# A change to a kernel

A Trainium2 kernel in raw Bass. Each change is traced through the code before it is run; then its result is given, and at the end why.

## The inputs

From the reference program:

~~~python
D_MODEL = 1024
BATCH = 1
SEQ = 256
DEPTH = 1
DEC_BATCH = 8
DEC_SEQ = 1
PAST_LEN = 2048
PAGE_SIZE = 128
A_WIDTH = D_MODEL // 2
A_HEADS = 8
A_HEAD_DIM = A_WIDTH // A_HEADS
B_WIDTH = D_MODEL - A_WIDTH
B_GROUPS = 8
MIX_WIDTH = A_WIDTH + B_WIDTH
IN_WIDTH = 2 * A_WIDTH + 3 * B_WIDTH
CHUNK = 128
CONV_W = 3
N_MEM = 256
X_HEADS = 4
X_HEAD_DIM = D_MODEL // X_HEADS
N_EXPERTS = 32
TOP_K = 4
D_EXPERT = D_MODEL
SWIGLU_LIMIT = 7.0
SWIGLU_ALPHA = 1.702
MOE_BLOCK = 128
EPS = 1e-5
kernel_name = "hybrid_spatialgate_shortconv_memxattn_moe_step"
_drawn_inputs = setup_inputs
def setup_inputs(seed: int = 0) -> dict:
    key = jax.random.key(seed)
    ks = jax.random.split(key, 32)
    f32 = jnp.float32
    nrm = lambda k, shape, s: jax.random.normal(k, shape, f32) * s
    gain = lambda k, shape: 1.0 + 0.05 * jax.random.normal(k, shape, f32)
    return {
        "x_prompt": nrm(ks[0], (BATCH, SEQ, D_MODEL), 1.0),
        "x_sample": nrm(ks[1], (DEC_BATCH, DEC_SEQ, D_MODEL), 1.0),
        "mem_prompt": nrm(ks[2], (BATCH, N_MEM, D_MODEL), 1.0),
        "cache_mem_k": nrm(ks[3], (DEPTH, DEC_BATCH, N_MEM, X_HEADS, X_HEAD_DIM), 1.0),
        "cache_mem_v": nrm(ks[4], (DEPTH, DEC_BATCH, N_MEM, X_HEADS, X_HEAD_DIM), 1.0),
        "state_conv": nrm(ks[5], (DEPTH, DEC_BATCH, CONV_W - 1, B_WIDTH), 1.0),
        "g_mix": gain(ks[6], (DEPTH, D_MODEL)),
        "w_in": nrm(ks[7], (DEPTH, D_MODEL, IN_WIDTH), D_MODEL ** -0.5),
        "g_v": gain(ks[8], (DEPTH, A_HEADS, A_HEAD_DIM)),
        "w_spatial": nrm(ks[9], (DEPTH, A_HEADS, CHUNK, CHUNK), CHUNK ** -0.5),
        "b_spatial": gain(ks[10], (DEPTH, A_HEADS, CHUNK)),
        "w_conv": nrm(ks[11], (DEPTH, CONV_W, B_WIDTH), CONV_W ** -0.5),
        "w_out": nrm(ks[12], (DEPTH, MIX_WIDTH, D_MODEL), MIX_WIDTH ** -0.5),
        "g_xattn": gain(ks[13], (DEPTH, D_MODEL)),
        "g_mem": gain(ks[14], (DEPTH, D_MODEL)),
        "w_q": nrm(ks[15], (DEPTH, D_MODEL, D_MODEL), D_MODEL ** -0.5),
        "w_k": nrm(ks[16], (DEPTH, D_MODEL, D_MODEL), D_MODEL ** -0.5),
        "w_v": nrm(ks[17], (DEPTH, D_MODEL, D_MODEL), D_MODEL ** -0.5),
        "w_xo": nrm(ks[18], (DEPTH, D_MODEL, D_MODEL), D_MODEL ** -0.5),
        "g_moe": gain(ks[19], (DEPTH, D_MODEL)),
        "w_router": nrm(ks[20], (DEPTH, D_MODEL, N_EXPERTS), D_MODEL ** -0.5),
        "b_router": nrm(ks[21], (DEPTH, N_EXPERTS), 0.01),
        "w_gate_up": nrm(ks[22], (DEPTH, N_EXPERTS, D_MODEL, 2 * D_EXPERT), D_MODEL ** -0.5),
        "b_gate_up": nrm(ks[23], (DEPTH, N_EXPERTS, 2 * D_EXPERT), 0.02),
        "w_down": nrm(ks[24], (DEPTH, N_EXPERTS, D_EXPERT, D_MODEL), D_EXPERT ** -0.5),
        "b_down": nrm(ks[25], (DEPTH, N_EXPERTS, D_MODEL), 0.02),
        "g_final": gain(ks[26], (D_MODEL,)),
    }
def setup_inputs(seed=0):
    import zlib
    import numpy as np
    out = dict(_drawn_inputs(seed))
    spreads = {}
    factors = {'g_xattn': 4.064, 'b_gate_up': 6.075, 'b_down': 7.036, 'b_router': 3.082}
    for name, (base, spread) in spreads.items():
        noise = np.random.default_rng([zlib.crc32(name.encode()), seed]).standard_normal(out[name].shape)
        drawn = base * np.exp(spread * noise) if base else spread * noise
        out[name] = __import__('jax').numpy.asarray(drawn.astype(out[name].dtype))
    for name, factor in factors.items():
        out[name] = (out[name] * factor).astype(out[name].dtype)
    return out
~~~

## The kernel

This version passes the check below. Parts that the changes do not touch are left out, as marked.

~~~python
from contextlib import ExitStack
import numpy as np
import concourse.bass as bass
from concourse import mybir
from concourse.alu_op_type import AluOpType as ALU
ACT = mybir.ActivationFunctionType
F32 = mybir.dt.float32
I32 = mybir.dt.int32
AX = mybir.AxisListType
P = 128
D = 1024
KT = D // P
NP_ = 256
NS = 8
T = NP_ + NS
TT = 3
NMEM = 256
HEADS = 4
NE = 32
TOPK = 4
SLOTS = 64
RING = 12
SLOT = 2048
UNITS = 6
RING_UNITS = 8
STEP_AT = [4, 10, 16, 22]
ROWS_GU = 2
ROWS_DN = 4
EPS = 1e-5
LIMIT = 7.0
ALPHA = 1.702
PARAM_WIDTH = [("g_mix", 8), ("g_xattn", 8), ("g_mem", 8), ("g_moe", 8), ("g_final", 8), ("g_v", 4),
               ("w_conv", 12), ("w00", 4), ("state", 64), ("b_sp", 512), ("router", 256), ("b_router", 32),
               ("b_gu", 512)]
PARAM_AT = {}
# ... lines 36 to 39 left out
NPARAM = _at
NGAIN = PARAM_AT["g_v"][0]
IN_CHUNKS = [2, 3, 0, 1, 4, 5, 8, 9, 6, 7]
FRONT_CHUNKS = ([("w_k", c) for c in range(4)] + [("w_v", c) for c in range(4)]
# ... lines 44 to 46 left out
NF = len(FRONT_CHUNKS)
CHUNK_AT = {key: n for n, key in enumerate(FRONT_CHUNKS)}
FIRST_PARTS = [(0, 2), (2, 4), (4, 8)]
GROUPS = ([("k", 0), ("k", 1), ("k", 2), "mem_ssq"] + [("k", m) for m in range(3, 8)]
# ... lines 51 to 60 left out
G = {name: n for n, name in enumerate(GROUPS)}
NG = len(GROUPS)
CONSTS = 10
LOGITS = NE + 8
NO_LOGIT = 1e30
FIRST_BANK = 6
LAST_PARTS = [(0, 2), (2, 4), (4, 6), (6, 7), (7, 8)]
ARENA = 23280
KEPT = 3 * D
LAST_BANK = 5
FINAL_BANKS = (0, 1, 2, 3, 4, 6, 7, 5)
Y_PARTS = [(0, 2), (2, 4), (4, 6), (6, 7), (7, 8)]
def build(nc, x_t, mem_t, w_k, w_v, w_in, w_out, w_q, w_xo, kc, vc, w_gu, w_dn, params, ws_t,
          b_down, y_t, mk_t, mv, conv_p, conv_s, chunk_v):
    front_dram = {"w_k": w_k, "w_v": w_v, "w_in": w_in, "w_out": w_out, "w_q": w_q, "w_xo": w_xo,
                  "kc": kc, "vc": vc}
    with ExitStack() as ctx:
        def sb(name, shape, dt=F32):
            return ctx.enter_context(nc.sbuf_tensor(name, shape, dt))
        def sem(name):
            return ctx.enter_context(nc.semaphore(name))
        ring = sb("ring", [P, RING, SLOT])
        resid = sb("resid", [P, KT, T])
# ... lines 84 to 86 left out
        before = sb("before", [P, P])
# ... lines 88 to 97 left out
        rstd = sb("rstd", [P, 2, T])
# ... lines 99 to 102 left out
        def view(at, *shape):
            n = int(np.prod(shape))
            v = arena[:, at:at + n]
            if len(shape) == 2:
                v = v.rearrange("p (a b) -> p a b", a=shape[0])
            elif len(shape) == 3:
                v = v.rearrange("p (a b c) -> p a b c", a=shape[0], b=shape[1])
            elif len(shape) == 4:
                v = v.rearrange("p (a b c d) -> p a b c d", a=shape[0], b=shape[1], c=shape[2])
            return v
# ... lines 113 to 116 left out
        at = 20 * T
# ... lines 118 to 165 left out
        at = 20 * T
# ... lines 167 to 173 left out
        at = last_at + D
# ... lines 175 to 180 left out
        y_hot = view(0, 2, D)
        tb = view(2 * D, KT, 2 * SLOTS)
        sig = view(3 * D, KT, SLOTS)
        hid = [view(3 * D + KT * SLOTS, KT, SLOTS), hid_odd]
# ... lines 185 to 187 left out
        g_hot = par[:, mix_at:mix_at + 2 * T].rearrange("p (a t) -> p a t", a=2)
        ps = ctx.enter_context(nc.psum_tensor("ps", [P, 8, 512], F32))
        def bank(name):
            return ps[:, G[name] % 8, :]
        def par_of(name):
            a, b = PARAM_AT[name]
            return par[:, a:b]
# ... lines 195 to 212 left out
        y_stored = sem("y_stored")
# ... lines 214 to 220 left out
        sq_ready = sem("sq_ready")
# ... lines 222 to 262 left out
        gu_copied = sem("gu_copied")
# ... lines 264 to 270 left out
        d_done = sem("d_done")
        y_left = sem("y_left")
        y_right = sem("y_right")
        side_filled = sem("side_filled")
        side_copied = sem("side_copied")
        c_filled = sem("c_filled")
        c_added = sem("c_added")
        final_ssq = sem("final_ssq")
        y_done = sem("y_done")
        rstd_spread = sem("rstd_spread")
        ga_filled = sem("ga_filled")
        ga_copied = sem("ga_copied")
        half_used = sem("half_used")
        kept_in = sem("kept_in")
        half_landed = [sem(f"half_landed{n}") for n in range(RING_UNITS)]
        first_copied = sem("first_copied")
        last_landed = [sem(f"last_landed{n}") for n in range(len(LAST_PARTS))]
        block = ctx.enter_context(nc.Block())
        def front_free(eng, n):
            kind, c = FRONT_CHUNKS[n]
            if kind == "kc" and c < NS - 1:
                eng.wait_ge(kc_used, c + 1)
            elif kind == "vc" and c < NS - 1:
                eng.wait_ge(vc_used, c + 1)
            else:
                last = {"w_k": ("k", 2 * c + 1), "w_v": ("v", c, 1), "w_in": ("in", 2 * c + 1),
                        "w_out": ("out", 2 * c + 1), "w_q": ("q", 2 * c + 1), "w_xo": ("xo", 2 * c + 1),
                        "kc": "sS", "vc": "oS"}[kind]
                eng.wait_ge(grp, G[last] + 1)
        def unit_buffer(n):
            if n < 2:
                return arena[:, unit_at[n]:unit_at[n] + 2 * SLOT]
            s = (NF + 2 * (n - 2)) % RING
            return ring[:, s:s + 2, :].rearrange("p a n -> p (a n)")
        def columns(t, first):
            pairs = t[:].rearrange("p a (q c) -> p a q c", c=2)
            return pairs[:, :, bass.ds(first, 1), :].rearrange("p a q c -> p a (q c)")
        def hot(t):
            return t[:].rearrange("p a (e s) -> p a e s", e=2)
        @block.sync
        def _(sp):
            def last_rows():
                return w_gu[NE - 1, KT - 2:KT].rearrange("k p n -> (k p) n").rearrange("(p j) n -> p (j n)", j=ROWS_GU)
            for part, (k, k_end) in enumerate(FIRST_PARTS):
                sp.dma_start(mem_raw[:, k:k_end, :], mem_t[:, k:k_end, :]).then_inc(mem_in[part], 16)
                sp.dma_start(ring[:, 0, 256 * k:256 * k_end], w_k[0, :, 256 * k:256 * k_end]).then_inc(
                    landed[0] if part == 2 else part_landed[part], 16)
            for n, (kind, c) in enumerate(FRONT_CHUNKS):
                if n == 2:
                    sp.dma_start(resid[:], x_t).then_inc(x_in, 16)
                if n == 0:
                    continue
                if (kind, c) == ("kc", 0):
                    sp.dma_start(kept[:], last_rows()[:, 2 * SLOT - KEPT:]).then_inc(kept_in, 16)
                if n >= RING:
                    front_free(sp, n - RING)
                sp.dma_start(ring[:, n % RING, :], front_dram[kind][c]).then_inc(landed[n % RING], 16)
            def gate_up(expert, number, u):
                n = number % RING_UNITS
                rows = w_gu[bass.ds(expert, 1), 2 * u:2 * u + 2].rearrange("a k p n -> (a k p) n")
                src = rows.rearrange("(p j) n -> p (j n)", j=ROWS_GU)
                sp.dma_start(unit_buffer(n), src).then_inc(unit_landed[n], 16)
            def down_rows(expert, u):
                rows = w_dn[bass.ds(expert, 1), 4 * u:4 * u + 4].rearrange("a k p n -> (a k p) n")
                return rows.rearrange("(p j) n -> p (j n)", j=ROWS_DN)
            def down(expert, number, u):
                n = number % RING_UNITS
                sp.dma_start(unit_buffer(n), down_rows(expert, u)).then_inc(unit_landed[n], 16)
            def first_units(n):
                if n == 0:
                    sp.wait_ge(grp, G["sS"] + 1)
                    sp.wait_ge(mix_stored, 48)
                elif n == 1:
                    sp.wait_ge(grp, G[("o", 7)] + 1)
                    sp.wait_ge(kv_stored, 32)
                else:
                    front_free(sp, NF - RING + 2 * (n - 2))
                    front_free(sp, NF - RING + 2 * (n - 2) + 1)
                gate_up(n // 4, n, n % 4)
            def unit_free(e, n):
                if n == 0:
                    sp.wait_ge(w_used, e * 4 - 1)
                elif n == 1:
                    sp.wait_ge(d_done, e - 1)
                elif n == 5:
                    sp.wait_ge(gu_done, e + 1)
                else:
                    sp.wait_ge(w_used, e * 4 + n - 2)
            def step(e, i, expert, next_expert, units=range(UNITS)):
                for n in units:
                    unit_free(e, n)
                    if n < 4:
                        gate_up(next_expert, STEP_AT[i] + n, n)
                    else:
                        down(expert, STEP_AT[i] + n, n - 4)
            for n in (0, 2, 3, 4, 5, 1, 6, 7):
                first_units(n)
            def rows_of(number):
                if number < 10:
                    return down_rows(0, number - 8)
                if number < 14:
                    rows = w_gu[2, 2 * (number - 10):2 * (number - 10) + 2].rearrange("k p n -> (k p) n")
                    return rows.rearrange("(p j) n -> p (j n)", j=ROWS_GU)
                return down_rows(1, number - 14)
            for n in range(RING_UNITS):
                for part in range(2):
# ... lines 377 to 382 left out
                    half = slice(SLOT * part, SLOT * part + SLOT)
                    sp.dma_start(unit_buffer(n)[:, half], rows_of(RING_UNITS + n)[:, half]).then_inc(
                        unit_landed[n] if part else half_landed[n], 16)
            for e in range(2, 4):
# ... lines 387 to 403 left out
                        step(again * NE + NE - 4 + i, i, NE - 4 + i, NE - 3 + i, range(UNITS if i < 2 else 3))
            last_step = turns * 4 + 2
            unit_free(last_step, 3)
            n = (STEP_AT[2] + 3) % RING_UNITS
            sp.dma_start(unit_buffer(n)[:, 0:2 * SLOT - KEPT], last_rows()[:, 0:2 * SLOT - KEPT]).then_inc(unit_landed[n], 16)
            step(last_step, 2, NE - 2, NE - 1, range(4, UNITS))
            for part, (k, k_end) in enumerate(LAST_PARTS):
                if k == 0:
                    sp.wait_ge(w_used, turns * 16 + 11)
                elif k == 4:
                    sp.wait_ge(d_done, turns * 4 + 2)
                u = k // 4
                columns_of = slice(D * (k % 4), D * (k % 4) + D * (k_end - k))
                sp.dma_start(unit_buffer((STEP_AT[3] + u) % RING_UNITS)[:, columns_of],
                             down_rows(NE - 1, u)[:, columns_of]).then_inc(last_landed[part], 16)
            for m, m_end in Y_PARTS:
                sp.wait_ge(y_done, m_end)
                sp.dma_start(y_t[:, m:m_end, :], resid[:, m:m_end, :]).then_inc(y_stored, 16)
            sp.wait_ge(y_stored, 16 * len(Y_PARTS))
            sp.wait_ge(kv_stored, 32)
            sp.wait_ge(mix_stored, 48)
        @block.gpsimd
        def _(pool):
            counts = {}
            def step(ins, s=pool_step):
                counts[s.name] = counts.get(s.name, 0) + 1
                ins.then_inc(s, 1)
                pool.wait_ge(s, counts[s.name])
# ... lines 432 to 468 left out
            def build_w(first, number):
                nc.gpsimd.tensor_tensor(hot(w_hot), hot(p_hot), columns(gate, first).unsqueeze(3).to_broadcast([P, TT, 2, SLOTS]),
                                        ALU.mult).then_inc(w_built, 1)
                pool.wait_ge(w_built, number)
                nc.gpsimd.tensor_tensor(columns(rank, first), columns(rank, first),
                                        sixty4[:].unsqueeze(1).to_broadcast([P, TT, 2]), ALU.subtract).then_inc(rank_cut, 1)
                pool.wait_ge(rank_cut, number)
# ... lines 476 to 489 left out
        def _(act):
# ... lines 491 to 493 left out
            def emptied_by(name):
                act.wait_ge(emptied, G[name] + 1)
            def root(name, v, mean_of=D):
                act.wait_ge(grp, G[name] + 1)
                ins = nc.scalar.activation(v, bank(name)[:, 0:v.shape[-1]], ACT.Sqrt, bias=eps[:], scale=1.0 / mean_of)
                ins.then_inc(std_ready, 1)
# ... lines 500 to 567 left out
            for n in range(6):
# ... lines 569 to 572 left out
                nc.scalar.activation(h_tok[n // 2][0:rows, 512 * (n % 2):512 * (n % 2) + 512], bank(("htok", n))[0:rows],
                                     ACT.Copy, scale=rstd_tok[0:rows, n // 2:n // 2 + 1]).then_inc(tok_copied, 1)
            act.wait_ge(ex_in, 1)
            nc.scalar.activation(ex[:], ex[:], ACT.Exp).then_inc(ex_out, 1)
            act.wait_ge(late_zero, 3)
            act.dma_start(y_hot[0:NE, 1, :], b_down).then_inc(bdn_in, 16)
            act.wait_ge(iters_ready, 2)
            end = act.value_load(iters[0:1, 0:1], min_val=8, max_val=40)
            turns = act.value_load(iters[0:1, 1:2], min_val=7, max_val=39)
            act.wait_ge(emptied, NG)
            def copy_gate_up():
                nc.scalar.activation(gu_sb.rearrange("p (a b) -> p a b", a=2), ps[:, 0:2, :], ACT.Copy).then_inc(gu_copied, 1)
            def copy_gathered(tile, half):
                nc.scalar.activation(xg[tile][:, 4 * half:4 * half + 4, :], ps[:, 5, :].rearrange("p (a b) -> p a b", a=4),
                                     ACT.Copy).then_inc(side_copied, 1)
            def sigmoid(e):
                act.wait_ge(g_ready, e + 1)
                nc.scalar.activation(sig[:], tb[:, :, 0:SLOTS], ACT.Sigmoid, scale=ALPHA).then_inc(sig_ready, 1)
            def four_experts(it, final):
                for i in range(4):
                    e, pair, nxt = it * 4 + i, it * 2 + i // 2, 1 - i // 2
                    pos = pair * 3 + 2 * (i % 2)
                    if i % 2 == 0:
                        act.wait_ge(side_filled, pos + 2)
                        nc.scalar.activation(g_hot[:, i // 2, :], ps[:, 5, 0:T], ACT.Copy).then_inc(side_copied, 1)
                        pos = pos + 1
                    if i % 2 and not final or i == 1:
                        act.wait_ge(side_filled, pos + 2)
                        copy_gathered(nxt, 1)
                    if not (final and i == 3):
                        sigmoid(e)
                    if not (final and i >= 2):
                        act.wait_ge(gu_done, e + 2)
                        act.wait_ge(t_done, e + 1)
                        copy_gate_up()
                        if i % 2 == 0:
                            act.wait_ge(side_filled, pos + 2)
                            copy_gathered(nxt, 0)
                    if final and i == 2:
                        act.wait_ge(gu_done, e + 2)
                        act.wait_ge(t_done, e + 1)
                        copy_gate_up()
                        sigmoid(e + 1)
                    act.wait_ge(d_done, e + 1)
                    row = SLOTS * (i % 2)
                    if final and i == 3:
                        for part in range(2):
                            at = 256 * part
                            nc.scalar.activation(y_hot[row:row + 64, 1, at:at + 256], ps[0:64, LAST_BANK, at:at + 256],
                                                 ACT.Copy).then_inc(y_left, 1)
                        continue
                    nc.scalar.activation(y_hot[row:row + 64, i // 2, 0:512], ps[0:64, 4, :], ACT.Copy).then_inc(y_left, 1)
            act.wait_ge(gu_done, 1)
            nc.scalar.activation(gu_sb.rearrange("p (a b) -> p a b", a=2), ps[:, FIRST_BANK:FIRST_BANK + 2, :],
                                 ACT.Copy).then_inc(first_copied, 1)
            with act.Fori(0, turns) as it:
                four_experts(it, False)
            four_experts(turns, True)
            nc.scalar.activation(warm[:], eps[:], ACT.Sqrt)
            for m in range(KT):
                act.wait_ge(c_added, end * 16 + m + 2)
                nc.scalar.activation(h_fm[:, m, :], resid[:, m, :], ACT.Square).then_inc(sq_ready, 1)
            act.wait_ge(final_ssq, 1)
            nc.scalar.activation(rstd[:, 0, 0:T // 4], ps[:, 0, 0:T // 4], ACT.Sqrt, bias=eps[:],
                                 scale=1.0 / D).then_inc(std_ready, 1)
        @block.vector
        def _(dve):
            for credit in (t_read, c_added, y_right):
                dve.sem_inc(credit, 1)
            TTN, TS, STT = nc.vector.tensor_tensor, nc.vector.tensor_scalar, nc.vector.scalar_tensor_tensor
            copy = nc.vector.tensor_copy
            steps = [0]
            def link(ins):
                steps[0] += 1
                ins.then_inc(dve_step, 1)
                dve.wait_ge(dve_step, steps[0])
            def filled(name, width=512):
                dve.wait_ge(grp, G[name] + 1)
                return bank(name)[:, 0:width]
            def bc(v, axis, shape):
                return v.unsqueeze(axis).to_broadcast(shape)
            def add_squares(src, m, first_square):
                if m == 0:
                    return
                dve.wait_ge(sq_ready, first_square + m)
                a = src[:, 0, :] if m == 1 else ssum[:, 0:T]
                ins = TTN(ssum[:, 0:T], a, src[:, m, :], ALU.add)
                if m < KT - 1:
                    link(ins)
                else:
                    ins.then_inc(sum_ready, 1)
            def inverse(n, v):
                dve.wait_ge(std_ready, n)
                nc.vector.reciprocal(v, v).then_inc(rstd_ready, 1)
                dve.wait_ge(rstd_ready, n)
            def build_p(pair):
                slots = slot_no[:].unsqueeze(1).unsqueeze(1).to_broadcast([P, TT, 2, SLOTS])
                ranks = columns(rank, pair).unsqueeze(3).to_broadcast([P, TT, 2, SLOTS])
                TTN(hot(p_hot), slots, ranks, ALU.is_equal).then_inc(p_built, 1)
            dve.wait_ge(gains_in, 16)
            for k in range(KT):
                dve.wait_ge(mem_in[min(k // 2, 2)], 16)
                TS(mem[:, k, :], mem_raw[:, k, :], par_of("g_mem")[:, k:k + 1], None, ALU.mult).then_inc(mem_ready, 1)
            dve.wait_ge(sq_ready, 2)
            nc.vector.tensor_reduce(ssum[:, 0:NMEM], sq[:, :, 0:NMEM].rearrange("p k t -> p t k"), AX.X,
                                    ALU.add).then_inc(sum_ready, 1)
            dve.wait_ge(x_in, 16)
            for k in range(KT):
                TS(h_fm[:, k, :], resid[:, k, :], par_of("g_mix")[:, k:k + 1], None, ALU.mult).then_inc(h_ready, 1)
            inverse(1, rstd[:, 0, 0:NMEM + 2])
            def mem_key(m):
                TTN(k_fm[:, m, :], filled(("k", m), NMEM), rstd[:, 0, 0:NMEM], ALU.mult).then_inc(emptied, 2 if m == 3 else 1)
# ... lines 685 to 699 left out
            def projected(m, n=1):
                TTN(proj[:, m, :], filled(("in", m), T), rstd[:, n, :], ALU.mult).then_inc(emptied, 1)
# ... lines 702 to 764 left out
            def normalise(n):
                dve.wait_ge(s_exp, n + 1)
                link(nc.vector.reciprocal(att_s[:, 2 * n:2 * n + 2], att_s[:, 2 * n:2 * n + 2]))
                for hh in range(2):
                    v = probs[:, n % 2, 2 * (n // 2) + hh, :]
                    TS(v, v, att_s[:, 2 * n + hh:2 * n + hh + 1], None, ALU.mult).then_inc(
                        emptied if hh else dve_step, 1)
                steps[0] += 1
# ... lines 773 to 782 left out
            def copy_probs(h):
                copy(probs_t[:, h, :, :], filled(("pT", h)).rearrange("p (m q) -> p m q", m=2)).then_inc(probs_copied, 1)
# ... lines 785 to 791 left out
            def attended(m):
                copy(o_fm[:, m, 0:NP_], filled(("o", m), NP_)).then_inc(emptied, 1)
# ... lines 794 to 857 left out
            def copy_quarter(n):
                dve.wait_ge(ga_filled, n + 1)
                ins = copy(xg[0][:, 2 * n:2 * n + 2, :], bank(("ga", n))[:, 0:256].rearrange("p (a b) -> p a b", a=2))
                ins.then_inc(ga_copied, 1)
# ... lines 862 to 867 left out
            link(nc.vector.reciprocal(gsum, gsum))
            TTN(gate[:], ex[:], bc(gsum, 2, [P, TT, NE]), ALU.mult).then_inc(gate_ready, 1)
            copy_quarter(1)
            copy_quarter(2)
            copy_quarter(3)
            copy(g_hot[0:NE, 1, :], filled("gT", T)[0:NE]).then_inc(emptied, 7)
            dve.wait_ge(emptied, NG)
            def combine(n, m):
                dve.wait_ge(c_filled, n + 1)
                TTN(resid[:, m, :], resid[:, m, :], ps[:, 6 + m % 2, 0:T], ALU.add).then_inc(c_added, 1)
            dve.wait_ge(iters_ready, 2)
            end = dve.value_load(iters[0:1, 0:1], min_val=8, max_val=40)
            turns = dve.value_load(iters[0:1, 1:2], min_val=7, max_val=39)
            def swiglu(e, expert, buffer):
                dve.wait_ge(t_done, e + 1)
                turned = ps[:, 2:4, :].rearrange("p a (k h s) -> p (a k) h s", h=2, s=SLOTS)
                both = tb.rearrange("p k (h s) -> p k h s", h=2)
                gate_v, up_v = tb[:, :, 0:SLOTS], tb[:, :, SLOTS:2 * SLOTS]
                for h in range(2):
                    bias = b_tiles[:, :, bass.ds(expert, 1), h, :].rearrange("p m a b -> p (a b) m")
                    TTN(both[:, :, h, :].rearrange("p (b m) s -> p b m s", b=2),
                        turned[:, :, h, :].rearrange("p (b m) s -> p b m s", b=2),
                        bc(bias, 3, [P, 2, ROWS_DN, SLOTS]), ALU.add).then_inc(t_read, 1)
                    dve.wait_ge(t_read, e * 2 + 2 + h)
                    if h == 0:
                        TS(gate_v, gate_v, LIMIT, None, ALU.min).then_inc(g_ready, 1)
                    else:
                        TS(up_v, up_v, LIMIT, -LIMIT, ALU.min, ALU.max).then_inc(u_ready, 1)
                dve.wait_ge(u_ready, e + 1)
                dve.wait_ge(g_ready, e + 1)
                STT(up_v, up_v, 1.0, gate_v, ALU.add, ALU.mult).then_inc(ug_ready, 1)
                dve.wait_ge(sig_ready, e + 1)
                dve.wait_ge(ug_ready, e + 1)
                TTN(hid[buffer][:], up_v, sig[:], ALU.mult).then_inc(hid_ready, 1)
            def combine_rows(e, i, rows):
                if rows[0] == 0:
                    dve.wait_ge(c_added, e * 4 + 1)
                for r in rows:
                    combine(e * 4 + r, 4 * (i % 2) + r)
            def four_experts(it, final):
                for i in range(4):
                    e, pair, expert0 = it * 4 + i, it * 2 + i // 2, (it & 7) * 4
                    if i % 2 == 0:
                        dve.wait_ge(side_filled, pair * 3 + 1)
                        dve.wait_ge(rank_cut, pair + 1)
                        build_p((pair + 1) & 15)
                    if final and i == 2:
                        combine_rows(e, i, (0, 1))
                        swiglu(e, expert0 + i, 0)
                        combine_rows(e, i, (2, 3))
                        combine_rows(e + 1, i + 1, range(4))
                        swiglu(e + 1, expert0 + i + 1, 1)
                    elif not (final and i == 3):
                        swiglu(e, expert0 + i, i % 2)
                        combine_rows(e, i, range(4))
                    dve.wait_ge(d_done, e + 1)
                    row = SLOTS * (i % 2)
                    if final and i == 3:
                        for part in range(2):
                            at = 256 * part
                            copy(y_hot[row:row + 64, 1, 512 + at:768 + at], ps[64:128, LAST_BANK, at:at + 256]).then_inc(y_right, 1)
                        continue
                    copy(y_hot[row:row + 64, i // 2, 512:1024], ps[64:128, 4, :]).then_inc(y_right, 1)
            with dve.Fori(0, turns) as it:
                four_experts(it, False)
            four_experts(turns, True)
            dve.wait_ge(c_added, end * 16 + 1)
            for m in range(KT):
                dve.wait_ge(c_filled, end * 16 + m + 1)
                TTN(resid[:, m, :], resid[:, m, :], ps[:, FINAL_BANKS[m], 0:T], ALU.add).then_inc(c_added, 1)
            inverse(5, rstd[:, 0, 0:T // 4])
            dve.wait_ge(c_added, end * 16 + 8 + 1)
            dve.wait_ge(rstd_spread, 1)
            for m in range(KT):
                tile = resid[:, m, :].rearrange("p (q t) -> p q t", q=4)
                STT(tile, tile, par_of("g_final")[:, m:m + 1], ps[:, 1:5, 0:T // 4],
                    ALU.mult, ALU.mult).then_inc(y_done, 1)
        @block.tensor
        def _(pe):
            for credit in (side_filled,):
                pe.sem_inc(credit, 1)
            mm, turn = nc.tensor.matmul, nc.tensor.transpose
            def keep_busy(b, n):
                for _ in range(n):
                    mm(b[:, 0:P], ones[:], ones[:], start=True, stop=True)
            def begin(name):
                if G[name] >= 8:
                    before_it = GROUPS[G[name] - 8]
                    if before_it[0] == "htok":
                        pe.wait_ge(tok_copied, before_it[1] + 1)
                    elif before_it[0] == "pT":
                        pe.wait_ge(probs_copied, before_it[1] + 1)
                    else:
                        pe.wait_ge(emptied, G[name] - 7)
                return bank(name)
            def chunk(key):
                n = CHUNK_AT[key]
                pe.wait_ge(landed[n % RING], 16 * (n // RING + 1))
                return ring[:, n % RING, :]
            def sum_squares(name, n, width, token_tiles=0):
                b = begin(name)
                pe.wait_ge(sum_ready, n)
                if width:
                    last = mm(b[:, 0:width], ones[:], ssum[:, 0:width], start=True, stop=True)
                for t in range(token_tiles):
                    last = mm(b[:, width + t:width + t + 1], ssum[:, P * t:P * t + P], ones[:, 0:1], start=True, stop=True)
                last.then_inc(grp, 1)
            def project(kind, m, source, c=None, ready=None):
                w = chunk((kind, m // 2)).rearrange("p (k n) -> p k n", k=KT)
                b = begin((kind if c is None else c, m))
                src = source(0)
                width = src.shape[-1]
                for k in range(KT):
                    if ready is not None and ready[1] + k >= 0:
                        pe.wait_ge(ready[0], ready[1] + k + 1)
                    last = mm(b[:, 0:width], w[:, k, P * (m % 2):P * (m % 2) + P], source(k),
                              start=(k == 0), stop=(k == KT - 1))
                last.then_inc(grp, 1)
# ... lines 986 to 1012 left out
            def gained(k):
                return h_fm[:, k, :]
# ... lines 1015 to 1042 left out
            def mixed(k):
                return proj[:, k if k < 4 else 8 + k, :]
# ... lines 1045 to 1078 left out
            def attend(m):
                b = begin(("o", m))
                pe.wait_ge(probs_copied, m // 2 + 1)
                for mt in range(2):
                    last = mm(b[:, 0:NP_], v_mem[:, mt, P * m:P * m + P], probs_t[:, m // 2, mt, :],
                              start=(mt == 0), stop=(mt == 1))
                last.then_inc(grp, 1)
# ... lines 1086 to 1129 left out
            def to_tokens(n):
                b = begin(("htok", n))
                width = P if n < 4 else NS
                pe.wait_ge(h_ready, 2 * KT + (8 if n % 2 else 4))
                for f in range(4):
                    pair = b[0:width, 2 * P * (f // 2):2 * P * (f // 2) + 2 * P]
                    by_row = pair.rearrange("t (j h i) -> t h i j", j=ROWS_GU, h=2)[:, f % 2]
                    last = turn(by_row,
                                h_fm[:, 4 * (n % 2) + f, P * (n // 2):P * (n // 2) + width], ident[:])
                last.then_inc(grp, 1)
# ... lines 1140 to 1161 left out
            def gather(b, n, parts=range(4), begun=False):
                for at, part in enumerate(parts):
                    first = 512 * n + P * part
                    for t in range(TT):
                        if begun and part == 0:
                            pe.wait_ge(p_built if t == 2 else first_p, 1 if t == 2 else t + 1)
                        last = mm(b[:, P * at:P * at + P], h_tok[t][:, first:first + P], p_hot[:, t, :],
                                  start=(t == 0), stop=(t == TT - 1))
                return last
            pe.wait_ge(late_zero, 3)
            pe.wait_ge(tok_copied, 6)
            def gather_quarter(n):
                return gather(begin(("ga", n)), n // 2, range(2 * (n % 2), 2 * (n % 2) + 2), begun=(n == 0))
# ... lines 1175 to 1179 left out
            def combine(n, r, m, pair):
                if r == 0:
                    pe.wait_ge(c_added, n + 1)
                elif r >= 2:
                    pe.wait_ge(c_added, n + r - 1 + 1)
                mm(ps[:, 6 + m % 2, 0:T], y_hot[:, pair, P * m:P * m + P], g_hot[:, pair, :],
                   start=True, stop=True).then_inc(c_filled, 1)
            def gate_up_unit(w, u, tile, half, bank=0, in_ring=2 * SLOT):
                for k in (2 * u, 2 * u + 1):
                    for n in range(2):
                        for h in range(2):
                            at = SLOT * (k % 2) + D * h + 512 * n
                            rows = w[:, at:at + 512] if at < in_ring else kept[:, at - in_ring:at - in_ring + 512]
                            last = mm(ps[64 * h:64 * h + 64, bank + n, :], tile[:, k, SLOTS * half:SLOTS * half + SLOTS],
                                      rows, start=(k == 0), stop=(k == KT - 1))
                    yield last
            def turn_gate_up(e):
                pe.wait_ge(first_copied, 1)
                pe.wait_ge(gu_copied, e + 1)
                pe.wait_ge(t_read, e * 2 + 1)
                for f in range(KT):
                    first = P * ROWS_DN * (f // ROWS_DN) + f % ROWS_DN
                    last = turn(ps[:, 2 + f // 4, P * (f % 4):P * (f % 4) + P],
                                gu_sb[:, first:first + ROWS_DN * (P - 1) + 1:ROWS_DN], ident[:])
                last.then_inc(t_done, 1)
            def turn_gates():
                b = begin("gT")
                pe.wait_ge(gate_ready, 1)
                for t in range(TT):
                    last = turn(b[0:NE, P * t:P * t + P], gate[:, t, :], ident[:])
                last.then_inc(grp, 4)
# ... lines 1211 to 1222 left out
            def four_experts(it, final):
                for i in range(4):
                    e, twin = it * 4 + i, it * 2 + i // 2
                    def unit(n):
                        number = STEP_AT[i] + n
                        if RING_UNITS <= number < 2 * RING_UNITS:
                            pe.wait_ge(half_landed[number % RING_UNITS], 16)
                        pe.wait_ge(unit_landed[number % RING_UNITS], it * 48 + 16 * (number // RING_UNITS + 1))
                        return unit_buffer(number % RING_UNITS)
# ... lines 1232 to 1242 left out
                    def gather_half():
                        pe.wait_ge(side_copied, pos + 1)
                        pe.wait_ge(p_built, twin + 2)
                        gather(ps[:, 5, :], i % 2).then_inc(side_filled, 1)
                    def combine_two(e, i, r):
                        if i % 2 == 0 and r == 0:
                            pe.wait_ge(y_left, e + 1)
                            pe.wait_ge(y_right, e + 1)
                        for n in (r, r + 1):
                            combine(e * 4, n, 4 * (i % 2) + n, 1 - i // 2)
                    if early:
                        combine_two(e, i, 0)
                    if not (final and i == 3):
                        pe.wait_ge(gu_copied, e + 1)
                        for u in range(4):
                            if i % 2 and u % 2 == 0:
# ... lines 1259 to 1264 left out
                            if i == 0:
                                first.then_inc(half_used, 1)
                            last.then_inc(w_used if u < 3 else gu_done, 1)
                            if i % 2:
# ... lines 1269 to 1280 left out
                                    combine_two(e + 1, i + 1, 2 * u - 2)
                                else:
                                    combine_two(e, i, 2 * u - 2)
                    pe.wait_ge(hid_ready, e + 1)
                    if final and i == 3:
                        pe.wait_ge(side_copied, turns * 6 + 5)
                        for part, (k, k_end) in enumerate(LAST_PARTS):
                            w = unit_buffer((STEP_AT[3] + k // 4) % RING_UNITS)
                            pe.wait_ge(last_landed[part], 16)
                            for k in range(k, k_end):
                                for h in range(2):
                                    at = D * (k % 4) + 512 * h
                                    last = mm(ps[64 * h:64 * h + 64, LAST_BANK, :], hid[1][:, k, :], w[:, at:at + 512],
                                              start=(k == 0), stop=(k == KT - 1))
                        last.then_inc(d_done, 1)
                        continue
                    pe.wait_ge(y_left, e + 1)
                    pe.wait_ge(y_right, e + 1)
                    for u in range(2):
                        w = unit(4 + u)
                        for k in range(4 * u, 4 * u + 4):
                            if early and k == 2:
                                turn_gate_up(e + 1)
                            for h in range(2):
                                at = D * (k % 4) + 512 * h
                                last = mm(ps[64 * h:64 * h + 64, 4, :], hid[i % 2][:, k, :], w[:, at:at + 512],
                                          start=(k == 0), stop=(k == KT - 1))
                        last.then_inc(d_done if u else w_used, 1)
                        if u == 0 and i % 2 == 0 and not (final and i == 2):
                            gather_half()
            with pe.Fori(0, turns) as it:
                four_experts(it, False)
            four_experts(turns, True)
            pe.wait_ge(c_added, end * 16 + 1)
            for m in range(KT):
                pe.wait_ge(y_left, end * 4 + (1 if m < 2 else 2))
                if m >= 4:
                    pe.wait_ge(y_right, end * 4 + (1 if m < 6 else 2))
                mm(ps[:, FINAL_BANKS[m], 0:T], y_hot[:, 1, P * m:P * m + P], g_hot[:, 1, :],
                   start=True, stop=True).then_inc(c_filled, 1)
            width = T // 4
            for m in range(KT):
                pe.wait_ge(sq_ready, 20 + m)
                for q in range(4):
                    last = mm(ps[32 * q:32 * q + 32, 0, 0:width], ones[:, 0:32], h_fm[:, m, width * q:width * q + width],
                              start=(m == 0), stop=(m == KT - 1), tile_position=(0, 32 * q))
# ... lines 1327 to 1332 left out
def feature_major(a):
    return np.ascontiguousarray(a.reshape(a.shape[0], -1, P).transpose(2, 1, 0))
def weight_chunks(w):
    k, n = w.shape[0] // P, w.shape[1] // 256
    return np.ascontiguousarray(w.reshape(k, P, n, 256).transpose(2, 1, 0, 3)).reshape(n, P, k * 256)
def kernel(**inputs):
# ... lines 1339 to 1370 left out
    for name, v in arrays.items():
        given[f"in_{name}"] = np.ascontiguousarray(v)
        args.append(nc.dram_tensor(f"in_{name}", v.shape, F32, kind="ExternalInput").ap())
    for name, shape in outs.items():
        args.append(nc.dram_tensor(f"out_{name}", shape, F32, kind="ExternalOutput").ap())
# ... lines 1376 to 1387 left out
~~~

## The check

Each version is built for the chip and then run in the instruction-level simulator with its race detector on. The run must end, and the outputs must be finite and agree with the reference within bounds. A version can fail by a data race, a semaphore race, a deadlock, NaN or inf, wrong values, a read of memory that it has not written, or a refusal by the build. The simulator fills memory that was never written with NaN and refuses most reads of bytes that still belong to an earlier tile.

## Change 1, to the kernel above

~~~diff
--- before.py
+++ after.py
@@ -64,12 +64,13 @@
 LOGITS = NE + 8
 NO_LOGIT = 1e30
 FIRST_BANK = 6
-LAST_PARTS = [(0, 2), (2, 4), (4, 6), (6, 7), (7, 8)]
+LAST_PARTS = [(0, 2, 0, 1024), (2, 4, 0, 1024), (4, 6, 0, 1024), (6, 8, 0, 512), (6, 8, 512, 1024)]
 ARENA = 23280
 KEPT = 3 * D
-LAST_BANK = 5
-FINAL_BANKS = (0, 1, 2, 3, 4, 6, 7, 5)
-Y_PARTS = [(0, 2), (2, 4), (4, 6), (6, 7), (7, 8)]
+LAST_BANKS = (5, 0)
+FINAL_BANKS = (1, 2, 3, 6, 7, 4, 5, 0)
+SCALED_EARLY = (0, 1, 2, 5)
+SCALED_LATE = (3, 4, 6, 7)
 def build(nc, x_t, mem_t, w_k, w_v, w_in, w_out, w_q, w_xo, kc, vc, w_gu, w_dn, params, ws_t,
           b_down, y_t, mk_t, mv, conv_p, conv_s, chunk_v):
     front_dram = {"w_k": w_k, "w_v": w_v, "w_in": w_in, "w_out": w_out, "w_q": w_q, "w_xo": w_xo,
@@ -278,13 +279,19 @@
         final_ssq = sem("final_ssq")
         y_done = sem("y_done")
         rstd_spread = sem("rstd_spread")
+        early_scaled = sem("early_scaled")
+        late_scaled = sem("late_scaled")
         ga_filled = sem("ga_filled")
         ga_copied = sem("ga_copied")
         half_used = sem("half_used")
         kept_in = sem("kept_in")
         half_landed = [sem(f"half_landed{n}") for n in range(RING_UNITS)]
         first_copied = sem("first_copied")
+        left_done = sem("left_done")
         last_landed = [sem(f"last_landed{n}") for n in range(len(LAST_PARTS))]
+        free_slot = NF % RING
+        scaled = ring[:, free_slot:free_slot + 2, :].rearrange("p a n -> p (a n)")[:, 0:KT * T].rearrange(
+            "p (k t) -> p k t", k=KT)
         block = ctx.enter_context(nc.Block())
         def front_free(eng, n):
             kind, c = FRONT_CHUNKS[n]
@@ -407,19 +414,21 @@
             n = (STEP_AT[2] + 3) % RING_UNITS
             sp.dma_start(unit_buffer(n)[:, 0:2 * SLOT - KEPT], last_rows()[:, 0:2 * SLOT - KEPT]).then_inc(unit_landed[n], 16)
             step(last_step, 2, NE - 2, NE - 1, range(4, UNITS))
-            for part, (k, k_end) in enumerate(LAST_PARTS):
+            for part, (k, k_end, c, c_end) in enumerate(LAST_PARTS):
                 if k == 0:
                     sp.wait_ge(w_used, turns * 16 + 11)
                 elif k == 4:
                     sp.wait_ge(d_done, turns * 4 + 2)
                 u = k // 4
-                columns_of = slice(D * (k % 4), D * (k % 4) + D * (k_end - k))
-                sp.dma_start(unit_buffer((STEP_AT[3] + u) % RING_UNITS)[:, columns_of],
-                             down_rows(NE - 1, u)[:, columns_of]).then_inc(last_landed[part], 16)
-            for m, m_end in Y_PARTS:
-                sp.wait_ge(y_done, m_end)
-                sp.dma_start(y_t[:, m:m_end, :], resid[:, m:m_end, :]).then_inc(y_stored, 16)
-            sp.wait_ge(y_stored, 16 * len(Y_PARTS))
+                by_row = [v.rearrange("p (k n) -> p k n", n=D)[:, k % 4:k % 4 + k_end - k, c:c_end]
+                          for v in (unit_buffer((STEP_AT[3] + u) % RING_UNITS), down_rows(NE - 1, u))]
+                sp.dma_start(by_row[0], by_row[1]).then_inc(last_landed[part], 16)
+            for m in (0, 4):
+                sp.wait_ge(y_done, m // 2 + 1)
+                sp.dma_start(y_t[:, m:m + 2, :], resid[:, m:m + 2, :]).then_inc(y_stored, 16)
+            sp.wait_ge(y_done, 4)
+            sp.dma_start(y_t[:, 6, :], resid[:, 6, :]).then_inc(y_stored, 16)
+            sp.wait_ge(y_stored, 16 * 5)
             sp.wait_ge(kv_stored, 32)
             sp.wait_ge(mix_stored, 48)
         @block.gpsimd
@@ -613,14 +622,17 @@
                         act.wait_ge(t_done, e + 1)
                         copy_gate_up()
                         sigmoid(e + 1)
-                    act.wait_ge(d_done, e + 1)
                     row = SLOTS * (i % 2)
                     if final and i == 3:
                         for part in range(2):
-                            at = 256 * part
-                            nc.scalar.activation(y_hot[row:row + 64, 1, at:at + 256], ps[0:64, LAST_BANK, at:at + 256],
-                                                 ACT.Copy).then_inc(y_left, 1)
+                            if part == 0:
+                                act.wait_ge(left_done, 1)
+                            else:
+                                act.wait_ge(d_done, e + 1)
+                            nc.scalar.activation(y_hot[row:row + 64, 1, 512 * part:512 * part + 256],
+                                                 ps[0:64, LAST_BANKS[part], 0:256], ACT.Copy).then_inc(y_left, 1)
                         continue
+                    act.wait_ge(d_done, e + 1)
                     nc.scalar.activation(y_hot[row:row + 64, i // 2, 0:512], ps[0:64, 4, :], ACT.Copy).then_inc(y_left, 1)
             act.wait_ge(gu_done, 1)
             nc.scalar.activation(gu_sb.rearrange("p (a b) -> p a b", a=2), ps[:, FIRST_BANK:FIRST_BANK + 2, :],
@@ -635,6 +647,13 @@
             act.wait_ge(final_ssq, 1)
             nc.scalar.activation(rstd[:, 0, 0:T // 4], ps[:, 0, 0:T // 4], ACT.Sqrt, bias=eps[:],
                                  scale=1.0 / D).then_inc(std_ready, 1)
+            for m in SCALED_LATE:
+                nc.scalar.activation(scaled[:, m, :], resid[:, m, :], ACT.Copy,
+                                     scale=par_of("g_final")[:, m:m + 1]).then_inc(late_scaled, 1)
+            act.wait_ge(y_done, 2)
+            act.dma_start(y_t[:, 2:4, :], resid[:, 2:4, :]).then_inc(y_stored, 16)
+            act.wait_ge(y_done, 5)
+            act.dma_start(y_t[:, 7, :], resid[:, 7, :]).then_inc(y_stored, 16)
         @block.vector
         def _(dve):
             for credit in (t_read, c_added, y_right):
@@ -904,6 +923,11 @@
                     dve.wait_ge(c_added, e * 4 + 1)
                 for r in rows:
                     combine(e * 4 + r, 4 * (i % 2) + r)
+            def combine_last(m):
+                if m == 0:
+                    dve.wait_ge(c_added, end * 16 + 1)
+                dve.wait_ge(c_filled, end * 16 + m + 1)
+                TTN(resid[:, m, :], resid[:, m, :], ps[:, FINAL_BANKS[m], 0:T], ALU.add).then_inc(c_added, 1)
             def four_experts(it, final):
                 for i in range(4):
                     e, pair, expert0 = it * 4 + i, it * 2 + i // 2, (it & 7) * 4
@@ -920,28 +944,39 @@
                     elif not (final and i == 3):
                         swiglu(e, expert0 + i, i % 2)
                         combine_rows(e, i, range(4))
-                    dve.wait_ge(d_done, e + 1)
                     row = SLOTS * (i % 2)
                     if final and i == 3:
                         for part in range(2):
-                            at = 256 * part
-                            copy(y_hot[row:row + 64, 1, 512 + at:768 + at], ps[64:128, LAST_BANK, at:at + 256]).then_inc(y_right, 1)
+                            if part == 0:
+                                dve.wait_ge(left_done, 1)
+                            else:
+                                dve.wait_ge(d_done, e + 1)
+                            copy(y_hot[row:row + 64, 1, 512 * part + 256:512 * part + 512],
+                                 ps[64:128, LAST_BANKS[part], 0:256]).then_inc(y_right, 1)
+                            if part == 0:
+                                combine_last(0)
                         continue
+                    dve.wait_ge(d_done, e + 1)
                     copy(y_hot[row:row + 64, i // 2, 512:1024], ps[64:128, 4, :]).then_inc(y_right, 1)
             with dve.Fori(0, turns) as it:
                 four_experts(it, False)
             four_experts(turns, True)
-            dve.wait_ge(c_added, end * 16 + 1)
-            for m in range(KT):
-                dve.wait_ge(c_filled, end * 16 + m + 1)
-                TTN(resid[:, m, :], resid[:, m, :], ps[:, FINAL_BANKS[m], 0:T], ALU.add).then_inc(c_added, 1)
-            inverse(5, rstd[:, 0, 0:T // 4])
+            for m in range(1, KT):
+                combine_last(m)
             dve.wait_ge(c_added, end * 16 + 8 + 1)
+            for m in SCALED_EARLY:
+                if m == SCALED_EARLY[-1]:
+                    inverse(5, rstd[:, 0, 0:T // 4])
+                TS(scaled[:, m, :], resid[:, m, :], par_of("g_final")[:, m:m + 1], None, ALU.mult).then_inc(early_scaled, 1)
+            dve.wait_ge(early_scaled, len(SCALED_EARLY))
             dve.wait_ge(rstd_spread, 1)
-            for m in range(KT):
-                tile = resid[:, m, :].rearrange("p (q t) -> p q t", q=4)
-                STT(tile, tile, par_of("g_final")[:, m:m + 1], ps[:, 1:5, 0:T // 4],
-                    ALU.mult, ALU.mult).then_inc(y_done, 1)
+            for m, m_end in ((0, 2), (2, 4), (4, 6), (6, 7), (7, 8)):
+                late = sum(n < m_end for n in SCALED_LATE)
+                if late:
+                    dve.wait_ge(late_scaled, late)
+                TTN(resid[:, m:m_end, :].rearrange("p k (q t) -> p k q t", q=4),
+                    scaled[:, m:m_end, :].rearrange("p k (q t) -> p k q t", q=4),
+                    bc(ps[:, 1:5, 0:T // 4], 1, [P, m_end - m, 4, T // 4]), ALU.mult).then_inc(y_done, 1)
         @block.tensor
         def _(pe):
             for credit in (side_filled,):
@@ -1184,6 +1219,14 @@
                     pe.wait_ge(c_added, n + r - 1 + 1)
                 mm(ps[:, 6 + m % 2, 0:T], y_hot[:, pair, P * m:P * m + P], g_hot[:, pair, :],
                    start=True, stop=True).then_inc(c_filled, 1)
+            def combine_last(m):
+                if m == 0:
+                    pe.wait_ge(c_added, end * 16 + 1)
+                pe.wait_ge(y_left, end * 4 + (1 if m < 4 else 2))
+                if m >= 2:
+                    pe.wait_ge(y_right, end * 4 + (1 if m < 6 else 2))
+                mm(ps[:, FINAL_BANKS[m], 0:T], y_hot[:, 1, P * m:P * m + P], g_hot[:, 1, :],
+                   start=True, stop=True).then_inc(c_filled, 1)
             def gate_up_unit(w, u, tile, half, bank=0, in_ring=2 * SLOT):
                 for k in (2 * u, 2 * u + 1):
                     for n in range(2):
@@ -1284,14 +1327,22 @@
                     pe.wait_ge(hid_ready, e + 1)
                     if final and i == 3:
                         pe.wait_ge(side_copied, turns * 6 + 5)
-                        for part, (k, k_end) in enumerate(LAST_PARTS):
+                        def last_rows(k, w, at, c):
+                            for h in range(2):
+                                first = D * at + 512 * c + 256 * h
+                                last = mm(ps[64 * h:64 * h + 64, LAST_BANKS[c], 0:256], hid[1][:, k, :], w[:, first:first + 256],
+                                          start=(k == 0), stop=(k == KT - 1))
+                            return last
+                        pe.wait_ge(gu_copied, e + 1)
+                        for part, (k, k_end, first, end_at) in enumerate(LAST_PARTS):
                             w = unit_buffer((STEP_AT[3] + k // 4) % RING_UNITS)
                             pe.wait_ge(last_landed[part], 16)
                             for k in range(k, k_end):
-                                for h in range(2):
-                                    at = D * (k % 4) + 512 * h
-                                    last = mm(ps[64 * h:64 * h + 64, LAST_BANK, :], hid[1][:, k, :], w[:, at:at + 512],
-                                              start=(k == 0), stop=(k == KT - 1))
+                                for c in range(first // 512, end_at // 512):
+                                    last = last_rows(k, w, k % 4, c)
+                            if part == 3:
+                                last.then_inc(left_done, 1)
+                                combine_last(0)
                         last.then_inc(d_done, 1)
                         continue
                     pe.wait_ge(y_left, e + 1)
@@ -1311,13 +1362,8 @@
             with pe.Fori(0, turns) as it:
                 four_experts(it, False)
             four_experts(turns, True)
-            pe.wait_ge(c_added, end * 16 + 1)
-            for m in range(KT):
-                pe.wait_ge(y_left, end * 4 + (1 if m < 2 else 2))
-                if m >= 4:
-                    pe.wait_ge(y_right, end * 4 + (1 if m < 6 else 2))
-                mm(ps[:, FINAL_BANKS[m], 0:T], y_hot[:, 1, P * m:P * m + P], g_hot[:, 1, :],
-                   start=True, stop=True).then_inc(c_filled, 1)
+            for m in range(1, KT):
+                combine_last(m)
             width = T // 4
             for m in range(KT):
                 pe.wait_ge(sq_ready, 20 + m)
~~~

### Trace

1. The hunks, in order.
 - Constants: `LAST_PARTS` entries gain a column range. `LAST_BANKS = (5, 0)`. `FINAL_BANKS` goes from (0,1,2,3,4,6,7,5) to (1,2,3,6,7,4,5,0). `SCALED_EARLY` and `SCALED_LATE` are new and `Y_PARTS` goes.
 - Allocations: semaphores `early_scaled`, `late_scaled`, `left_done`; `scaled` is a view of ring slots `NF % RING` and the next.
 - Sync queue: last down DMAs by row and column range; three y stores on this queue.
 - Scalar engine: the `d_done` wait moves, the last copies use two banks, four scaled tiles are written, two y stores are issued.
 - Vector engine: `combine_last`, copies from two banks, `scaled`, one wide multiply per group.
 - Tensor engine: `combine_last`, the last down product in banks 5 and 0, combine 0 issued before part 4. The final sum of squares is untouched.

2. Last down DMAs. For k=0, 2, 4, 6 the row range is `k % 4` to `k % 4 + 2`: 0:2, 2:4, 0:2, 2:4 of a [P,4,1024] view. Parts 3 and 4 take rows 2:4 of the second unit, columns 0:512 and 512:1024. Together the five parts cover 8 rows × 1024 once. The waits at k == 0 and k == 4 stay, and parts 3 and 4 follow on the same queue. Each part has its own `last_landed`, five in all, so the loads are complete.

3. Column layout of the last product. `first = D * at + 512 * c + 256 * h` puts columns 512c+256h onwards at partitions 64h of `LAST_BANKS[c]`. The scalar copy takes partitions 0:64 to `y_hot` columns 512c to 512c+256, and the vector copy takes 64:128 to 512c+256 to 512c+512. These agree. The `start` at k=0 clears one bank in the two quadrants written; h=0 and h=1 use different quadrants and c uses different banks, so no group clears another.

4. Is bank 0 free for that product? Earlier it held gate and up results. `pe.wait_ge(gu_copied, e + 1)` is added. Where the count starts is in lines left out, but `turn_gate_up(e)` waits for the same value before reading expert e's copy, so it means that the last expert's copy out of banks 0 and 1 is done. The same wait covers bank 1 for combine 0. Bank 5 keeps its `side_copied` wait.

5. Waits of `combine_last` on the tensor engine. Tile m reads `y_hot` columns 128m onwards. m=0,1 need scalar part 0; m=2,3 vector part 0; m=4,5 scalar part 1; m=6,7 vector part 1. The code waits `y_left` at +1 for m<4 and +2 after, and `y_right` at +1 for m in 2..5 and +2 for m=6,7. That matches. Rows 0:64 come from the i=2 expert, whose increments precede these counts. The old code read the same base `end * 4`.

6. Banks of the eight final products. m=0 uses 1 (step 4). m=1,2 use 2 and 3, last read by the last `swiglu`, before `hid_ready`. m=3,4 use 6 and 7, covered by `c_added` at `end * 16 + 1`. m=5 uses 4, read before the i=2 `y_left` and `y_right`. m=6 uses 5 and m=7 uses 0, covered by both counts at +2. Each product therefore finds its bank empty when it writes.

7. What next touches bank 0 after product 7? The unchanged loop does: `pe.wait_ge(sq_ready, 20 + m)` and then matmuls into `ps[32 * q:32 * q + 32, 0, 0:width]`, with `start=(k...)` in the form `start=(m == 0)`, width 66. Before the change bank 0 held product m=0. Now `FINAL_BANKS[7]` is 0. The question is whether sum-of-squares m=0 waits for the vector engine's read of product 7.

8. The meaning of `sq_ready` 20. Call N the increments before the final eight. The old loop waits up to 27. It ends only if N+8 ≥ 27, and its m=7 matmul waits for its own square only if N+8 ≤ 27. So N=19 and 20 is the first final square alone.

9. The chain behind that square. The scalar engine does `act.wait_ge(c_added, end * 16 + m + 2)`, at m=0 `end * 16 + 2`. `c_added` starts with credit 1, so this is met by the vector engine's add of product 0 only. That add is now even issued between the two last copies, before the copies of part 1. Square 0 needs nothing from products 1 to 7.

10. By hand on the tensor queue: products 1 to 7 are issued; product 7 writes bank 0, columns 0:264, all partitions, and increments `c_filled` to `end * 16 + 8`. Next is `sq_ready >= 20`, probably met by then, and the sum-of-squares matmul writes bank 0, columns 0:66, in four quadrants. The reader is `TTN(resid[:, 7, :], ..., ps[:, FINAL_BANKS[7], 0:T], ALU.add)`, which waits for `c_filled` at `end * 16 + 8`. It comes after the adds of the earlier tiles in its queue.

11. Is there any other edge from the vector read of tile 7 back to the tensor engine before sum-of-squares 0? The candidates: `sq_ready` 21 to 26 reach only to adds 1 to 6; 27 includes add 7, but guards only the m=7 matmul; the `y_left` and `y_right` waits precede product 7. None orders it. In the old layout, the read of bank 0 was add 0 itself, which `sq_ready` 20 does cover, so moving the bank removed that order. The Trainium skill's PSUM page says that a TensorE write and a VectorE read in one bank and quadrant raise a collision and that the chip does not arbitrate. Here even the same bytes are involved, and a `start` write would replace columns 0:66 of product 7.

12. Remaining places. `scaled` needs 8×264 = 2112 floats of 4096; those slots are unit buffer 2. Its last content is number 18, read by the i=2 gate-up products of the final pass, long before either engine writes `scaled`. Every tile of `scaled` is written: 0,1,2,5 by the vector engine, 3,4,6,7 by the scalar one. The late counts for the five groups are 0,1,2,3,4, in the order 3,4,6,7.

13. Stores: `y_done` reaches 5; stores wait 1, 3, 4 on one queue and 2, 5 on the other; five stores make 80, and only the full 80 is awaited. The wide multiply takes one SBUF and one PSUM tensor, four dims, which is legal. The vector engine's wait on product 0 between its copies depends on scalar part 0 and `left_done` only, so no cycle forms. The lines that spread rstd into banks 1 to 4 are left out; nothing rests on them.

14. Weighing: data movement, counts and store waits hold. One hazard stands, on printed lines: the first sum-of-squares matmul writes bank 0 with no order against the vector read of product 7 there. It is structural, so a race detector should report it on any schedule. Wrong values in tile 7 would follow as a later symptom. A data race in PSUM is the forecast.

Verdict before the run: it fails with a data race (chance of passing: 4 in 100).

### Result

The version failed with a data race.

~~~text
PsumBankConflict: PSUM bank conflict (core 0): DVE READ(ps) and the earlier PE WRITE(ps) both use PSUM bank 0, partitions 0-31, and nothing orders them: the earlier instruction is PE instruction #3140 and engine DVE is only synchronized with PE instructions through #3131.
Prior Instruction I-4507 :  PE Matmult wait:S[sq_ready]>=22 out=[dt.float32@ps_set:[[4096, 32], [1, 66]]] in=[dt.float32@arena_set+18296:[[23280, 128], [1, 66]], dt.float32@ones_set:[[128, 128], [1, 32]]] start_tensor_calc=False stop_tensor_calc=False tile_size=(128, 32) tile_position=(0, 0) 
Current Instruction I-2391 : DVE TensorTensor wait:S[c_filled]>=R[DVE_tmp_2388] out=[dt.float32@resid_set+1848:[[2112, 128], [1, 264]]] in=[dt.float32@resid_set+1848:[[2112, 128], [1, 264]], dt.float32@ps_set:[[4096, 128], [1, 264]]] op=AluOpType.add  update:S[c_added]++1
~~~

## Trying a fix

Steps 7 to 11 found it: I-4507, waiting `sq_ready` 22, is the m=2 square sum writing bank 0; I-2391, at `resid_set+1848` (7 × 264), is add 7 reading it. Bank 1 was read by add 0, which `sq_ready` 20 covers, so the sum belongs there.

~~~diff
--- before.py
+++ after.py
@@ -646,5 +646,5 @@
                 nc.scalar.activation(h_fm[:, m, :], resid[:, m, :], ACT.Square).then_inc(sq_ready, 1)
             act.wait_ge(final_ssq, 1)
-            nc.scalar.activation(rstd[:, 0, 0:T // 4], ps[:, 0, 0:T // 4], ACT.Sqrt, bias=eps[:],
+            nc.scalar.activation(rstd[:, 0, 0:T // 4], ps[:, 1, 0:T // 4], ACT.Sqrt, bias=eps[:],
                                  scale=1.0 / D).then_inc(std_ready, 1)
             for m in SCALED_LATE:
@@ -1369,5 +1369,5 @@
                 pe.wait_ge(sq_ready, 20 + m)
                 for q in range(4):
-                    last = mm(ps[32 * q:32 * q + 32, 0, 0:width], ones[:, 0:32], h_fm[:, m, width * q:width * q + width],
+                    last = mm(ps[32 * q:32 * q + 32, 1, 0:width], ones[:, 0:32], h_fm[:, m, width * q:width * q + width],
                               start=(m == 0), stop=(m == KT - 1), tile_position=(0, 32 * q))
             last.then_inc(final_ssq, 1)
~~~

Add 0 reads bank 1 before square 0, and products 1 to 7 use other banks, so the sum is ordered. The new risk is the spread, which puts rstd into banks 1 to 4: it likely waits for `rstd_ready`, which follows the square root's read of bank 1. A left-out line that names bank 0, or touches bank 1 sooner, would break this. No count changes, so a pass is likely. Chance of passing: 86 in 100.

The patched version passed the check.

The run confirms that with the square sum in bank 1 the reported conflict is gone and the outputs agree with the reference; the patched version was not run on a chip. The patch cures the fault by using an order that already existed, and adds no wait. It gives up no overlap and no part of the change. The forecast guessed at left-out lines for the spread, and the pass found no conflict there.

## Why change 1 failed

The rule, from the Trainium skill's PSUM page, is that a TensorE write and a VectorE read of one bank and quadrant must not overlap, and the hardware does not arbitrate. By that page, an overlap on a chip raises a `PSUM_COLLISION` error and colliding reads return wrong data. Before the change the sum's bank held product 0, whose add the first wait covered.

The trace in hindsight. Steps 9 to 11 decided it, and they hold. Step 10 named the m=0 matmul, while the message names m=2; both belong to the same unordered run.

The start of the `sq_ready` count in step 8 was inferred from the old loop, and step 4 rested partly on left-out lines for `gu_copied`. In step 13, "nothing rests on them" was false: the last multiplies read banks 1 to 4, which the spread fills. The same step said that product 0 depends on scalar part 0 and `left_done` only; `combine_last(0)` also waits for `c_added` at `end * 16 + 1`, which earlier adds in the vector queue meet, so it is still true that no cycle forms. The patched version's pass found nothing against the column layout, the waits, `scaled` and the stores in the simulator.

To carry over. When a change permutes which PSUM bank each product uses, take the next write to every bank and quadrant and check that some order, by its own wait or through an earlier one, puts it after the read of the product now there. A wait that covered the old first product's read need not cover the last one's.
